# A change to a kernel

A Trainium2 kernel in raw Bass. Each change is traced through the code before it is run; then its result is given, and at the end why.

## The inputs

From the reference program:

~~~python
D_MODEL = 1024
BATCH = 1
SEQ = 128
DEPTH = 1
DEC_BATCH = 1
DEC_SEQ = 512
PAST_LEN = 128
GRID_W = 64
RET_HEADS = 4
RET_DK = 128
RET_DV = 256
RET_CHUNK = 128
HG_HEADS = 8
HG_DK = 128
HG_DV = 128
HG_CHUNK = 32
D_FF = 2816
N_MOD = 9
ROPE_BASE = 10000.0
EPS = 1e-6
RET_QK = RET_HEADS * RET_DK
RET_V = RET_HEADS * RET_DV
HG_KW = HG_HEADS * HG_DK
HG_VW = HG_HEADS * HG_DV
SPLITS = (RET_QK, RET_QK, RET_V, RET_V, HG_KW, HG_KW, HG_KW, HG_VW, HG_VW, D_MODEL, D_MODEL)
IN_WIDTH = sum(SPLITS)
kernel_name = 'hybrid_retention_hgrn2_diffusion_step'
_drawn_inputs = setup_inputs
def setup_inputs(seed: int = 0) -> dict:
    key = jax.random.key(seed)
    ks = jax.random.split(key, 24)
    f32 = jnp.float32
    def nrm(k, shape, scale):
        return jax.random.normal(k, shape, f32) * scale
    ret_base = jnp.asarray(np.log(2.0 ** (5.0 + np.arange(RET_HEADS)) - 1.0), f32)
    return {
        'x_prompt': nrm(ks[0], (BATCH, SEQ, D_MODEL), 1.0),
        'x_sample': nrm(ks[1], (DEC_BATCH, DEC_SEQ, D_MODEL), 1.0),
        'state_ret': nrm(ks[2], (DEC_BATCH, DEPTH, 2, RET_HEADS, RET_DK, RET_DV), 0.5),
        'state_hgrn': nrm(ks[3], (DEC_BATCH, DEPTH, 2, HG_HEADS, HG_DK, HG_DV), 0.5),
        'c': nrm(ks[4], (DEC_BATCH, D_MODEL), 1.0),
        'c_ctx': nrm(ks[5], (D_MODEL,), 1.0),
        'ada_w': nrm(ks[6], (DEPTH, D_MODEL, N_MOD * D_MODEL), 0.5 * D_MODEL ** -0.5),
        'ada_b': nrm(ks[7], (DEPTH, N_MOD * D_MODEL), 0.01),
        'norm_w': 1.0 + nrm(ks[8], (DEPTH, 3, D_MODEL), 0.01),
        'ffn1_w13': nrm(ks[9], (DEPTH, D_MODEL, 2 * D_FF), D_MODEL ** -0.5),
        'ffn1_w2': nrm(ks[10], (DEPTH, D_FF, D_MODEL), D_FF ** -0.5),
        'ffn2_w13': nrm(ks[11], (DEPTH, D_MODEL, 2 * D_FF), D_MODEL ** -0.5),
        'ffn2_w2': nrm(ks[12], (DEPTH, D_FF, D_MODEL), D_FF ** -0.5),
        'w_in': nrm(ks[13], (DEPTH, D_MODEL, IN_WIDTH), D_MODEL ** -0.5),
        'ret_decay': ret_base[None, None, :] + nrm(ks[14], (DEPTH, 2, RET_HEADS), 0.1),
        'hg_lb_logits': nrm(ks[15], (2, DEPTH + 1, HG_KW), 0.1),
        'hg_norm_w': 1.0 + nrm(ks[16], (DEPTH, HG_VW), 0.01),
        'w_ret_proj': nrm(ks[17], (DEPTH, RET_V, D_MODEL), RET_V ** -0.5),
        'w_hg_proj': nrm(ks[18], (DEPTH, HG_VW, D_MODEL), HG_VW ** -0.5),
        'w_o': nrm(ks[19], (DEPTH, D_MODEL, D_MODEL), D_MODEL ** -0.5),
        'final_norm_w': 1.0 + nrm(ks[20], (D_MODEL,), 0.01),
    }
def setup_inputs(seed=0):
    import zlib
    import numpy as np
    out = dict(_drawn_inputs(seed))
    spreads = {}
    factors = {'state_ret': 25.176,
     'state_hgrn': 31.125,
     'norm_w': 5.296,
     'hg_norm_w': 48.202,
     'final_norm_w': 34.274}
    for name, (base, spread) in spreads.items():
        noise = np.random.default_rng([zlib.crc32(name.encode()), seed]).standard_normal(out[name].shape)
        drawn = base * np.exp(spread * noise) if base else spread * noise
        out[name] = __import__('jax').numpy.asarray(drawn.astype(out[name].dtype))
    for name, factor in factors.items():
        out[name] = (out[name] * factor).astype(out[name].dtype)
    return out
~~~

## The kernel

This version passes the check below. Parts that the changes do not touch are left out, as marked.

~~~python
from contextlib import ExitStack
import numpy as np
import concourse.bass as bass
from concourse import mybir
F32 = mybir.dt.float32
F32R = mybir.dt.float32r
U32 = mybir.dt.uint32
ALU = mybir.AluOpType
ACT = mybir.ActivationFunctionType
P = 128
D_MODEL = 1024
KT = D_MODEL // P
CTX, LAT = 128, 512
T = CTX + LAT
# ... lines 15 to 17 left out
RET_HEADS, RET_DK, RET_DV = 4, 128, 256
HG_HEADS, HG_DK, HG_DV = 8, 128, 128
GRID_W = 64
ROPE_BASE = 10000.0
EPS = 1e-6
N_MOD = 9
LEVELS = 7
TINY = 2.0 ** -62
SH1, SC1, G1, SH2, SC2, G2, SH3, SC3, G3 = range(N_MOD)
# ... lines 27 to 32 stand in the diff
GATE_ADA = ((0, 7), (7, 14), (14, 20))
SLOTS = 3
CREDIT = 4
PHASES = []
for _f in (1, 2):
    if _f == 2:
# ... lines 39 to 44 left out
    for _c, _n in enumerate(FF_CHUNKS):
# ... lines 46 to 59 left out
class Stream:
    def __init__(self):
        self.phase, at, slots, sets, order = {}, 0, [0] * SLOTS, [0, 0], []
        for name, steps, slot, group in PHASES:
            self.phase[name] = (steps, slot, group, at, tuple(slots), tuple(sets))
            order += list(slot) * steps
            at += steps * len(slot)
            for s in slot:
# ... lines 68 to 71 left out
        for name, (steps, slot, _, base, _, _) in self.phase.items():
            for p in range(len(slot)):
                gaps = []
                for i in range(steps):
                    n = base + i * len(slot) + p
# ... lines 77 to 79 left out
    def index(self, name, p, i):
        _, slot, _, base, _, _ = self.phase[name]
        return base + i * len(slot) + p
# ... lines 83 to 86 left out
    def loads(self, name, p, i):
        _, slot, _, _, slots, _ = self.phase[name]
        return slots[slot[p]] + i * slot.count(slot[p]) + slot[:p].count(slot[p]) + 1
# ... lines 90 to 92 left out
ST = Stream()
class Ada:
# ... lines 95 to 101 left out
    def slot(self, name, at):
# ... lines 103 to 109 left out
C_NAMES = [("ada_b", 72), ("norm_w", 24), ("final_w", 8), ("hg_w", 8), ("lb", 32), ("decay", 8), ("kpos", 2)]
def shape_constants():
    s, t = np.arange(P)[:, None], np.arange(P)[None, :]
    ident = (s == t).astype(np.float32)
    q = RET_DK // 4
    freq = np.float32(ROPE_BASE) ** (-np.arange(q, dtype=np.float32) / np.float32(q))
    n = np.arange(LAT)
    row, col = (n // GRID_W).astype(np.float32), (n % GRID_W).astype(np.float32)
    ang = np.concatenate([freq[:, None] * row, freq[:, None] * row, freq[:, None] * col, freq[:, None] * col])
    ang = ang.astype(np.float32)
    cos = np.concatenate([np.ones((P, CTX), np.float32), np.cos(ang)], 1)
    sin = np.concatenate([np.zeros((P, CTX), np.float32), np.sin(ang)], 1)
    sin = np.where((np.arange(P) // q % 2 == 0)[:, None], -sin, sin).astype(np.float32)
    dist = np.abs(t - s).astype(np.float32)
    upper, lower = (t >= s).astype(np.float32), (t <= s).astype(np.float32)
    rows = np.stack([np.broadcast_to(t + 1, (P, P)), np.broadcast_to(P - t, (P, P))], 1).astype(np.float32)
    masks = np.zeros((P, LEVELS, P), np.uint32)
# ... lines 127 to 129 left out
    kpos = np.stack([P - 1 - np.arange(P), np.arange(P)], 1).astype(np.float32)
    return dict(ident=ident, cos=cos, sin=sin, dist=dist, upper=upper, lower=lower,
                rows=rows.reshape(P, 2 * P), masks=masks.reshape(P, LEVELS * P)), kpos
def build(nc, d):
    ctx = ExitStack()
    with ctx:
        def sb(name, shape, dt=F32, scope=ctx):
            return scope.enter_context(nc.sbuf_tensor(name, shape, dt))
        def sem(name):
            return ctx.enter_context(nc.semaphore(name))
# ... lines 140 to 144 left out
        small = {n: sb("in_" + n, [P, w]) for n, w in C_NAMES}
        mod = sb("mod", [P, N_MOD, KT, 2])
        ident, ones = sb("ident", [P, P]), sb("ones", [P, P])
# ... lines 148 to 151 left out
        c_row, ada_sum = sb("c_row", [P, 2, D_MODEL]), sb("ada_sum", [P, KT, 2])
        scope = ExitStack()
        ada_head = sb("ada_head", [P, HEAD_ADA, KT * P], F32, scope)
        scope.close()
        scope = ExitStack()
# ... lines 157 to 162 left out
        pair_raw = sb("pair_raw", [P, 2, 2 * D_MODEL], F32, stage)
        pair_sum = sb("pair_sum", [P, 4, D_MODEL // 2], F32, stage)
        stage.close()
        x_norm = sb("x_norm", [P, KT, T], F32, scope)
        ada_end = sb("ada_end", [P, 6 * D_MODEL - KT * T], F32, scope)
# ... lines 168 to 171 left out
        stage.close()
        rstd = sb("rstd", [P, T], F32, scope)
        z_bias = sb("z_bias", [P, 4, 2], F32, scope)
        stage = ExitStack()
        t_hi, t_lo = sb("t_hi", [P, 3, KT // 2, HT], F32R, stage), sb("t_lo", [P, 3, KT // 2, HT], F32R, stage)
        ada_raw = sb("ada_raw", [P, ADA_SLOTS, D_MODEL], F32, stage)
# ... lines 178 to 184 stand in the diff
        pair_p1 = log_ms[:, 0:HT]
        pair_dump = [t.rearrange("p a n -> p (a n)")[:, 0:D_MODEL] for t in pair_out]
        mixer = ExitStack()
        o_hg = sb("o_hg", [P, KT, T], F32, mixer)
        pre = sb("pre", [P, 6, T], F32, mixer)
        scope = ExitStack()
# ... lines 191 to 205 left out
        scope = ExitStack()
# ... lines 207 to 222 left out
        scope = ExitStack()
# ... lines 224 to 227 left out
        merged, merge_dump = sb("merged", [P, KT - 2, T], F32, scope), sb("merge_dump", [P, D_MODEL], F32, scope)
# ... lines 229 to 231 left out
        ret_dump = o_ret[:, 6:8, :].rearrange("p k t -> p (k t)")[:, 0:D_MODEL]
# ... lines 233 to 237 left out
        acc = [ctx.enter_context(nc.psum_tensor(f"acc{g}", [P, 2, 512], F32)) for g in range(2)]
        mix = [ctx.enter_context(nc.psum_tensor(f"mix{g}", [P, 2, 512], F32)) for g in range(2)]
        acc_v = [a[:, :, 0:HT] for a in acc]
        mix_v = [m[:, :, 0:HT] for m in mix]
        mix_r = [m[:].rearrange("p b n -> p (b n)") for m in mix]
# ... lines 243 to 246 left out
        evacuated = [sem(f"acc_evacuated{g}") for g in range(2)]
        mixed = [sem(f"mix_evacuated{g}") for g in range(2)]
        in_c, in_crow, in_small, in_tab = sem("in_c"), sem("in_crow"), sem("in_small"), sem("in_tab")
        in_more = sem("in_more")
        in_x = [sem(f"in_x{n}") for n in range(2)]
# ... lines 252 to 257 stand in the diff
        small_done, small_act = sem("small_done"), sem("small_act")
        coef_done, head_coef = sem("coef_done"), sem("head_coef")
        half_done, half_evac = sem("half_slab_done"), sem("half_evacuated")
        zhi_done, zlo_done, z_pad, z_used = sem("zhi_done"), sem("zlo_done"), sem("z_pad"), sem("z_used")
        z_out, z_full = sem("z_out"), sem("z_full")
        sq_done, sq_summed, rstd_done, log_done = sem("sq_done"), sem("sq_summed"), sem("rstd_done"), sem("log_done")
# ... lines 264 to 272 left out
        def load_slab(sp, name, p, i):
            slot = ST.phase[name][1][p]
            sp.wait_ge(split_done, ST.slot_clear(name, p, i))
            sp.dma_start(raw[:, slot, :], d["w"][ST.index(name, p, i)]).then_inc(loaded[slot], 16)
        def split_slab(pool, name, p, i):
            slot = ST.phase[name][1][p]
            pool.wait_ge(loaded[slot], 16 * ST.loads(name, p, i))
            pool.wait_ge(slab_done, ST.slot_clear(name, p, i))
            pool.sem_inc(pool_waited, 1)
            pool.tensor_scalar(w_hi[:, slot, :], raw[:, slot, :], 1.0, 1.0, ALU.mult, ALU.mult).then_inc(hi_done, 1)
            pool.wait_ge(hi_done, ST.index(name, p, i) + 1)
            pool.tensor_tensor(w_lo[:, slot, :], raw[:, slot, :], w_hi[:, slot, :].bitcast(F32),
                               ALU.subtract).then_inc(split_done, 1)
        def split_hi_act(act, name, p, i):
            slot = ST.phase[name][1][p]
            act.wait_ge(loaded[slot], 16 * ST.loads(name, p, i))
            act.wait_ge(slab_done, ST.slot_clear(name, p, i))
            wide = slice(0, FF_CHUNKS[0] * P if name in ("down10", "down20") else KT * P)
            act.activation(w_hi[:, slot, wide], raw[:, slot, wide], ACT.Copy).then_inc(hi_done, 1)
        def split_lo_dve(dve, name, p, i):
            slot = ST.phase[name][1][p]
            dve.wait_ge(hi_done, ST.index(name, p, i) + 1)
            wide = slice(0, FF_CHUNKS[0] * P if name in ("down10", "down20") else KT * P)
            dve.tensor_tensor(w_lo[:, slot, wide], raw[:, slot, wide], w_hi[:, slot, wide].bitcast(F32),
                              ALU.subtract).then_inc(split_done, 1)
        def products(pe, name, p, k, src_hi, src_lo, k_tiles=KT, banks=(0, 1)):
            _, slots, sets, _, _, _ = ST.phase[name]
            s, g = slots[p], sets[p]
            for n, (w, r) in enumerate(((w_hi, src_hi), (w_hi, src_lo), (w_lo, src_hi))):
                tile = r[k] if isinstance(r, list) else r[:, k, :]
                for b in banks:
                    last = pe.matmul(acc[g][:, b, 0:HT], w[:, s, k * P:(k + 1) * P], tile[:, b * HT:(b + 1) * HT],
# ... lines 305 to 316 left out
        def project_scaled(pe, name, n, use):
            z_hi, z_lo = Z_TILES[n]
            for p in range(Z_SLABS[n]):
# ... lines 320 to 324 left out
                for k in range(KT):
                    if p == 0:
                        pe.wait_ge(zlo_done, KT * (n - 1) + k + 1)
                    for m, (w, r) in enumerate(((w_hi, z_hi), (w_hi, z_lo), (w_lo, z_hi))):
                        for b in range(2):
                            wide = HT + 2 * b
                            last = pe.matmul(acc[g][:, b, 0:wide], w[:, s, k * P:(k + 1) * P], r[:, k, b * HT:b * HT + wide],
# ... lines 332 to 349 left out
                        norm_pe(pe, n, 0, use)
        def projected(eng, name, p, i):
            eng.wait_ge(slab_done, ST.after(name, p, i))
        def acc_read(eng, name, p, i):
            eng.wait_ge(evacuated[ST.phase[name][2][p]], ST.uses(name, p, i) + 1)
# ... lines 355 to 361 stand in the diff
            norm4 = [norm3[0], norm3[1] + 1]
        def mix_free(pe, g, n):
            pe.wait_ge(mixed[g], n)
        def load_ada(sp, name, i, spots):
# ... lines 366 to 405 stand in the diff
                if at == first:
                    dve.wait_ge(ada_moved, m + 1)
                else:
                    dve.wait_ge(ada_read, ADA_SLOTS + m)
                dve.wait_ge(ada_loaded[s], 16 * ADA.loads(name, i, at))
                for e in range(2):
                    product = dve.tensor_tensor_reduce(out=dump, in0=ada_raw[:, s, :], in1=c_row[:, e, :],
                                                       scale=1.0, scalar=0.0, op0=ALU.mult, op1=ALU.add,
                                                       accum_out=ada_sum[:, at - first, e:e + 1])
# ... lines 415 to 418 left out
            if spots[-1] == last:
# ... lines 420 to 422 left out
                ada_bias(dve, m + HEAD_ADA, count, ada_sum[:, 0:count, :]).then_inc(ada_moved, count)
# ... lines 424 to 454 left out
        def square_add(dve, n, k, b=None):
            dve.wait_ge(sq_done, sq_index(n, k, b) + 1)
            if k >= 4:
                dve.wait_ge(sq_added, add_index(n, k - 2, b) + 1)
            s = sq_sum[:, k % 2, span(b)]
            dve.tensor_tensor(s, s, square[:, k % 2, span(b)], ALU.add).then_inc(sq_added, 1)
        def norm_pe(pe, n, b, use):
            mix_free(pe, 1, use)
            odd = add_index(n, 5, b) + 1
            even = add_index(n, 6, b) + 1
            for step, (tile, counter, value) in enumerate(((sq_sum[:, 1, :], sq_added, odd), (sq_sum[:, 0, :], sq_added, even),
                                                           (square[:, 1, :], sq_done, sq_index(n, KT - 1, b) + 1))):
                pe.wait_ge(counter, value)
                for half in ((0, 1) if b is None else (b,)):
                    last = pe.matmul(mix[1][:, half, 0:HT], ones[:], tile[:, half * HT:(half + 1) * HT],
# ... lines 470 to 475 left out
        def norm_rstd_act(act, n, b=None):
            at = NORM[n, b]
            act.wait_ge(sq_summed, at + 1)
            act.activation(shaped(log_ms, b), mean_square(b), ACT.Ln, bias=eps[:, 0:1], scale=1.0 / D_MODEL).then_inc(log_done, 1)
            act.wait_ge(log_done, at + 1)
            act.activation(rstd[:, span(b)], log_ms[:, span(b)], ACT.Exp, scale=-0.5).then_inc(rstd_done, 1)
        def norm_newton_dve(dve, n, b, use):
# ... lines 483 to 485 left out
            dve.scalar_tensor_tensor(out=shaped(log_ms, b), in0=mean_square(b), scalar=D_MODEL * EPS, in1=shaped(rstd, b),
                                     op0=ALU.add, op1=ALU.mult).then_inc(mixed[1], 1)
            dve.wait_ge(mixed[1], use + (b or 0) + 1)
# ... lines 489 to 491 left out
            dve.scalar_tensor_tensor(out=r, in0=t, scalar=1.5, in1=r,
                                     op0=ALU.add, op1=ALU.mult).then_inc(rstd_done, 1)
            dve.wait_ge(rstd_done, at + 3)
        def scaled_dve(dve, n, k, b=None):
            for lo, hi, e in segments(b):
                last = dve.scalar_tensor_tensor(out=x_norm[:, k, lo:hi], in0=x[:, k, lo:hi],
                                                scalar=mod[:, 3 * n + 1, k, e:e + 1], in1=rstd[:, lo:hi],
                                                op0=ALU.mult, op1=ALU.mult)
            last.then_inc(xn_done, 1)
# ... lines 501 to 509 left out
        def tile_lo_dve(dve, n, k, b=None):
            dve.wait_ge(hhi_done, TILES[n, b] + k + 1)
            for lo, hi, e in segments(b):
                last = dve.scalar_tensor_tensor(out=h_lo[:, k, lo:hi], in0=x_norm[:, k, lo:hi],
                                                scalar=mod[:, 3 * n, k, e:e + 1], in1=h_hi[:, k, lo:hi].bitcast(F32),
                                                op0=ALU.add, op1=ALU.subtract)
            last.then_inc(hlo_done, 1)
# ... lines 517 to 552 left out
        def tail_stats_dve(dve, n, part, use):
# ... lines 554 to 558 left out
            dve.tensor_tensor(z_lo[:, :, T:T + 2], mod[:, 3 * n, :, :], z_hi[:, :, T:T + 2].bitcast(F32), ALU.subtract).then_inc(z_pad, 1)
# ... lines 560 to 569 left out
        def tail_stats_act(act, n):
            act.activation(Z_TILES[n][0][:, :, T:T + 2], mod[:, 3 * n, :, :], ACT.Copy).then_inc(z_pad, 1)
# ... lines 572 to 628 left out
        def scaled_uhi_act(act, j):
# ... lines 630 to 634 left out
            act.activation(u_hi[:, j, 0:T], u_full[:], ACT.Copy).then_inc(uhi_done, 1)
# ... lines 636 to 638 left out
        def norm3_dve(dve):
# ... lines 640 to 642 left out
            scaled_dve(dve, 2, 1)
            tile_lo_dve(dve, 2, 0)
            scaled_dve(dve, 2, 2)
            tile_lo_dve(dve, 2, 1)
            scaled_up_dve(dve, 0)
            split_lo_dve(dve, "up20", 3, 0)
            split_lo_dve(dve, "up20", 0, 1)
            for k in range(3, 6):
                scaled_dve(dve, 2, k)
                tile_lo_dve(dve, 2, k - 1)
# ... lines 653 to 655 left out
            for k in range(6, KT):
                scaled_dve(dve, 2, k)
                tile_lo_dve(dve, 2, k - 1)
            tile_lo_dve(dve, 2, KT - 1)
            scaled_up_dve(dve, 1)
            scaled_ulo_dve(dve, 1)
        def norm3_act(act):
            tail_stats_act(act, 2)
            act.preload_act_table_set("silu_and_others")
# ... lines 665 to 676 left out
        def norm4_dve(dve, use):
            name = LAST[3]
            for k in range(6):
                residual_tile(dve, name, k // 4, k % 4, G3)
                if k >= 3:
                    square_add(dve, 3, k - 1)
            residual_tile(dve, name, STEP, 2, G3, 0)
            square_add(dve, 3, 5)
            residual_tile(dve, name, STEP, 3, G3, 0)
            square_add(dve, 3, 6, 0)
# ... lines 687 to 690 left out
            square_add(dve, 3, 6, 1)
# ... lines 692 to 699 left out
        def norm4_act(act):
            act.preload_act_table_set("natural_log_exp_and_others")
# ... lines 702 to 704 left out
            square_act(act, 3, 7, 0)
            norm_rstd_act(act, 3, 0)
            square_act(act, 3, 6, 1)
            square_act(act, 3, 7, 1)
            norm_rstd_act(act, 3, 1)
        def head_act(act):
# ... lines 711 to 752 stand in the diff
            for e in range(2):
                for half in range(2):
# ... lines 755 to 762 stand in the diff
            for k in range(KT):
                pe.wait_ge(hlo_done, k + 1)
                for p in range(2):
                    products(pe, "up10", p, k, h_hi, h_lo)
        def up_act(act, f, c):
            name = f"up{f}{c}"
            act.preload_act_table_set("silu_and_others")
            with act.Fori(1 if name == "up20" else 0, FF_CHUNKS[c] // 2) as i:
                for half in range(2):
# ... lines 772 to 776 left out
                    act.activation(u_hi[:, j, 0:T], u_full[:], ACT.Copy).then_inc(uhi_done, 1)
        def up_dve(dve, f, c, base):
# ... lines 779 to 789 left out
            with dve.Fori(first, last) as i:
                for half in range(2):
                    half_step(i, half)
                    ada_tiles(dve, name, 2 * (i - first) + half if first else 2 * i + half, (0, 1), 0, 1, head_dump[:])
            half_step(last, 0)
            ada_tiles(dve, name, 2 * (last - first), (0, 1), 0, 1, head_dump[:])
# ... lines 796 to 816 left out
        def pair_bank(kind, j):
            if kind == "P1":
                return mix[1][:, j % 2, 0:HT]
            tile, bank = {"P2": (acc[0], 0), "P6": (acc[0], 1), "P5": (acc[1], 0), "P7": (acc[1], 1),
                          "P3": (mix[0], 0), "P4": (mix[0], 1)}[kind]
# ... lines 822 to 834 left out
        def load_pairs(sp, q, then=None):
# ... lines 836 to 858 left out
        def pair_hi_act(act, q, j, kind):
# ... lines 860 to 868 left out
            slot, lo = pair_half(q, kind, j)
            act.activation(w_hi[:, slot, lo:lo + HALF_W], pair_weight(j, kind), ACT.Copy).then_inc(pair_hi, 1)
        def pair_lo_dve(dve, q, j, kind):
# ... lines 872 to 874 left out
            slot, lo = pair_half(q, kind, j)
            dve.tensor_tensor(w_lo[:, slot, lo:lo + HALF_W], pair_weight(j, kind),
                              w_hi[:, slot, lo:lo + HALF_W].bitcast(F32), ALU.subtract).then_inc(pair_lo, 1)
        def pair_product(pe, q, j, kind):
            slot, lo = pair_half(q, kind, j)
# ... lines 880 to 918 left out
        def pair_c11_dve(dve, q, j):
# ... lines 920 to 924 left out
            dve.tensor_tensor(pair_quarters(j)[:, :, 0, :], both(pair_p1), acc_v[0], ALU.add).then_inc(c11_out, 1)
        def pair_u3_dve(dve, q, j):
            dve.wait_ge(pair_done, pair_at(q, "P7", j) + 1)
            dve.wait_ge(c11_out, PAIRS * q + j + 1)
            dve.tensor_tensor(pair_quarters(j)[:, :, 1, :], both(pair_out[j % 2][:, 2, :]), acc_v[1], ALU.add).then_inc(u3_out, 1)
        def pair_c12_dve(dve, q, j):
# ... lines 931 to 933 left out
            dve.tensor_tensor(pair_out[j % 2][:, 1:3, :], pair_quarters(j)[:, :, 1, :], mix_v[0], ALU.add).then_inc(c12_out, 1)
            dve.wait_ge(c12_out, m + 1)
            last = pair_out[j % 2][:, 3, :]
            dve.tensor_tensor(last, last, acc[1][:, 0, 0:HT], ALU.add).then_inc(c22_out, 1)
# ... lines 938 to 948 left out
        def pair_p1_act(act, q, j):
# ... lines 950 to 953 left out
            act.activation(pair_p1, mix[1][:, j % 2, 0:HT], ACT.Copy).then_inc(p1_out, 1)
# ... lines 955 to 957 left out
        def pair_uhi_act(act, q, j):
            act.wait_ge(pair_gated, PAIRS * q + j + 1)
            act.activation(halves(u_hi[:, j, 0:T]), pair_linear(j), ACT.Copy).then_inc(uhi_done, 1)
# ... lines 961 to 1041 left out
        def token_sums_act(act, f):
            act.wait_ge(hlo_done, TILES[2 * f - 2, None] + KT)
            for k in range(HALF_K):
                for tile in (k, HALF_K + k):
                    for lo, hi, e in segments(None):
                        last = act.activation(x_norm[:, tile, lo:hi], x_norm[:, tile, lo:hi], ACT.Identity,
                                              bias=mod[:, 6 * f - 6, tile, e:e + 1])
# ... lines 1049 to 1051 left out
            for n in range(KT - 2):
                split_hi_act(act, name, (n + 2) % 4, (n + 2) // 4)
                if n in TOKEN_SUMS:
# ... lines 1055 to 1057 left out
                    act.activation(h_hi[:, k, HT:T], t_sum[:, 3, :], ACT.Copy).then_inc(t_hi_done, 1)
# ... lines 1059 to 1118 left out
        def make_scale(dve, n):
# ... lines 1120 to 1122 left out
            dve.scalar_tensor_tensor(out=sc, in0=sc, scalar=1.0, in1=nw, op0=ALU.add, op1=ALU.mult).then_inc(coef_done, 1)
# ... lines 1124 to 1165 left out
        def small_chain_act(act):
# ... lines 1167 to 1169 left out
            act.activation(gam_tmp[:, 0, :], gam_tmp[:, 0, :], ACT.Exp, scale=-1.0).then_inc(small_act, 1)
# ... lines 1171 to 1192 left out
        def hg_evac(act, h, p):
# ... lines 1194 to 1204 left out
            act.activation(halves(pre[:, p, :]), acc_v[g], ACT.Copy).then_inc(evacuated[g], 1)
        def hg_start_act(act, h, squares=None, evac=None):
# ... lines 1207 to 1213 left out
            for src, dst, sc in order + ((O_, out_sig, 1.0),):
# ... lines 1215 to 1223 left out
                act.activation(dst[:], pre[:, src, :], ACT.Sigmoid, scale=sc).then_inc(hg_sig, 1)
# ... lines 1225 to 1227 left out
            for n, (g, after) in enumerate(((g_f, squares), (g_b, evac))):
                act.wait_ge(hg_gate, 2 * h + n + 1)
                act.activation(g[:], g[:], ACT.Ln, bias=lb[:, bass.ds(KT * n + h, 1)]).then_inc(hg_ln, 1)
# ... lines 1231 to 1235 left out
        def hg_act(act, m, h, next_evac, slabs):
# ... lines 1237 to 1240 left out
            act.activation(v_tok[:].rearrange("p c t -> p (c t)"), mix_r[0][:, 0:T], ACT.Copy).then_inc(mixed[0], 1)
# ... lines 1242 to 1260 left out
            for n in range(2):
                act.wait_ge(hg_ktok, 2 * m + n + 1)
                act.activation(k_tok[:, n].rearrange("p c t -> p (c t)"), mix_r[n][:, 0:4 * P],
                               ACT.Copy).then_inc(mixed[n], 1)
# ... lines 1265 to 1278 left out
            act.activation(halves(o_sq[:]), mix_v[1], ACT.Ln, bias=eps[:, 0:1], scale=1.0 / HG_DV).then_inc(mixed[1], 1)
            act.wait_ge(mixed[1], Uses.hg[1] + HG1 * (m + 1))
            act.activation(o_rstd[:], o_sq[:], ACT.Exp, scale=-0.5).then_inc(hg_rstd, 1)
# ... lines 1282 to 1324 left out
        def hg_score_read(dve, m, u):
            dve.wait_ge(hg_lev, (LEVELS + 1) * m + u + 1)
            flat = att[:].rearrange("p c t -> p (c t)")
            if u == 0:
                dve.tensor_copy(flat, mix_r[0][:, 0:T]).then_inc(mixed[0], 1)
            else:
                g, before = (u - 1) % 2, (u - 1) // 2
                dve.wait_ge(mixed[g], (Uses.hg[0] + HG0 * m + 2 if g == 0 else Uses.hg[1] + HG1 * m + 1) + before)
                mask = masks[:, u - 1, :].unsqueeze(1).to_broadcast([P, NT, P])
                dve.sem_inc(dve_waited, 1)
                dve.copy_predicated(att[:], mask, tiles5(mix_r[u % 2][:, 0:T])).then_inc(mixed[u % 2], 1)
        def hg_start_dve(dve, h):
# ... lines 1337 to 1340 left out
            def keys(at):
# ... lines 1342 to 1348 left out
                dve.tensor_tensor(k_sum[:], k_f[:], k_b[:], ALU.add).then_inc(hg_qk, 1)
# ... lines 1350 to 1355 left out
        def hg_sums_dve(dve, h):
# ... lines 1357 to 1367 left out
            dve.tensor_tensor(tiles5(k_b[:]), p_b[:, :, 0:P], tiles5(k_b[:]), ALU.add).then_inc(hg_keyed, 1)
# ... lines 1369 to 1371 left out
        def hg_dve(dve, m, h, slabs):
# ... lines 1373 to 1390 left out
            dve.tensor_copy(s_fin[:, 1, :], mix[1][:, 1, 0:P]).then_inc(hg_fin, 1)
# ... lines 1392 to 1407 left out
            dve.scalar_tensor_tensor(out=o_gated[:], in0=mix_r[0][:, 0:T], scalar=small["hg_w"][:, bass.ds(m, 1)],
                                     in1=out_gate[:], op0=ALU.mult, op1=ALU.mult).then_inc(mixed[0], 1)
            dve.wait_ge(mixed[0], Uses.hg[0] + HG0 * (m + 1))
# ... lines 1411 to 1445 left out
        def hg_out_pe(pe, m):
            pe.wait_ge(hg_state, 6 * m + 6)
            pe.wait_ge(mixed[1], Uses.hg[1] + HG1 * m + 4)
# ... lines 1449 to 1513 left out
        def ret_tables_act(act):
            act.wait_ge(tab_in, 16 * 4)
            for n in range(RET_HEADS):
# ... lines 1517 to 1520 left out
                act.activation(e_mat[n][:, 1, :], dist, ACT.Exp, scale=log_gam[:, RET_HEADS + n:RET_HEADS + n + 1]).then_inc(rt_exp, 1)
        def ret_tables_dve(dve):
# ... lines 1523 to 1526 left out
            for n in range(RET_HEADS):
                dve.wait_ge(rt_tmp, 2 + n + 1)
                dve.tensor_tensor(d_mat[:, n, :], e_mat[n][:, 0, :], e_mat[n][:, 1, :], ALU.add).then_inc(rt_dmat, 1)
        def ret_evac(act, h, p):
# ... lines 1531 to 1545 left out
            func, scale = (ACT.Silu if p >= G0_ else ACT.Copy), (float(RET_DK) ** -0.5 if p == K_ else 1.0)
            act.activation(halves(r_pre[:, p, :]), acc_v[g], func, scale=scale).then_inc(evacuated[g], 1)
# ... lines 1548 to 1553 left out
        def ret_v_act(act, m):
            act.wait_ge(rt_out, 2 * m + 1)
            for e in range(2):
                act.wait_ge(rt_vt, 2 * m + e + 1)
                act.activation(r_v[:, :, e, :], tiles5(mix_r[e][:, 0:T]), ACT.Copy).then_inc(mixed[e], 1)
# ... lines 1559 to 1568 left out
        def ret_act(act, m, h):
# ... lines 1570 to 1574 left out
            else:
                act.wait_ge(rt_kq, 2 * RET_HEADS)
                gate_evac(act, 0, 0, 0)
                for k in range(HG_EARLY):
                    if k == 2:
                        act.wait_ge(rt_qdec, 2 * RET_HEADS)
                        act.wait_ge(mixed[0], Uses.ret[0] + RT0 * m + 2)
# ... lines 1582 to 1584 left out
                    act.activation(hg_hi[k], o_hg[:, k, :], ACT.Copy).then_inc(part_hi, 1)
# ... lines 1586 to 1596 left out
            act.activation(halves(r_tmp[:, 0, :]), mix_v[0], ACT.Ln, bias=eps[:, 0:1], scale=1.0 / RET_DV).then_inc(mixed[0], 1)
            act.wait_ge(mixed[0], Uses.ret[0] + RT0 * (m + 1))
            act.activation(r_tmp[:, 1, :], r_tmp[:, 0, :], ACT.Exp, scale=-0.5).then_inc(rt_rstd, 1)
# ... lines 1600 to 1610 left out
        def ret_turn_dve(dve, m):
# ... lines 1612 to 1615 left out
            for w, (p, dst) in enumerate(((K_, 0), (Q2_, 1))):
# ... lines 1617 to 1621 left out
                dve.tensor_tensor(r_rot[:, dst, :], r_rot[:, dst, :], r_tmp[:, w, :], ALU.add).then_inc(rt_kq, 1)
        def ret_dve(dve, m, last):
# ... lines 1624 to 1630 left out
            dve.tensor_tensor(r_att[:], tiles5(mix_r[0][:, 0:T]), d_mat[:, bass.ds(m, 1), :].to_broadcast([P, NT, P]),
                              ALU.mult).then_inc(mixed[0], 1)
# ... lines 1633 to 1636 left out
            dve.tensor_scalar(r_ktok[:, 1, 1:4, :], kt5[:, 2:5, :], k_decay[:, bass.ds(RET_HEADS + m, 1)], None,
                              ALU.mult).then_inc(mixed[1], 1)
# ... lines 1639 to 1645 left out
            for n in range(3):
                for w in range(2):
# ... lines 1648 to 1652 left out
                    dve.scalar_tensor_tensor(out=r_srun[:, w, n, :], in0=old,
                                             scalar=c_decay[:, bass.ds(RET_HEADS * w + m, 1)],
                                             in1=kv, op0=ALU.mult, op1=ALU.add).then_inc(rt_state, 1)
# ... lines 1656 to 1660 left out
            for e in range(2):
                dve.wait_ge(rt_osq, 2 * m + e + 1)
                acc_read(dve, "ret", G0_ + e, m)
                dve.tensor_tensor(r_pre[:, G0_ + e, :], mix_r[e][:, 0:T], r_pre[:, G0_ + e, :], ALU.mult).then_inc(mixed[e], 1)
            dve.wait_ge(mixed[1], Uses.ret[1] + RT1 * (m + 1))
            dve.wait_ge(mixed[0], Uses.ret[0] + RT0 * (m + 1))
# ... lines 1667 to 1676 left out
        def ret_scores_pe(pe, m):
            pe.wait_ge(rt_kq, 2 * m + 2)
            mix_free(pe, 0, Uses.ret[0] + RT0 * m + 1)
# ... lines 1680 to 1683 left out
            mix_free(pe, 1, Uses.ret[1] + RT1 * m + 1)
            for c in range(NT):
                cols = slice(c * P, (c + 1) * P)
                last = pe.transpose(mix_r[1][:, cols], r_rot[:, 0, cols], ident[:])
            last.then_inc(rt_kt, 1)
        def ret_kv_pe(pe, m):
            tiles = ((0, 1, 2, 3), (0, 2, 3, 4))
            for w in (1, 0):
                mix_free(pe, 1, Uses.ret[1] + RT1 * m + 2)
                if w == 0:
                    mix_free(pe, 0, Uses.ret[0] + RT0 * m + 2)
                for j, c in enumerate(tiles[w]):
# ... lines 1696 to 1712 left out
        def ret_ss_pe(pe, m):
            pe.wait_ge(rt_osq, 2 * m + 2)
            mix_free(pe, 0, Uses.ret[0] + RT0 * m + 3)
            for b in range(2):
                for e in range(2):
                    last = pe.matmul(mix[0][:, b, 0:HT], ones[:], r_tmp[:, e, b * HT:(b + 1) * HT],
# ... lines 1719 to 1725 left out
        def merge_dve(dve, i, odd):
            acc_read(dve, *branch_slab(1, i, odd))
            dve.tensor_tensor(merged_tile(2 * i + odd), sig_buf[:, 2 * odd, :], sig_buf[:, 2 * odd + 1, :],
                              ALU.add).then_inc(merge_done, 1)
# ... lines 1730 to 1737 left out
        def merged_tile(n):
            return sig_buf[:, 2 * (n % 2), :] if isinstance(n, int) and n >= KT - 2 else merged[:, n, :]
        def merged_lo(dve, k):
            dve.wait_ge(part_hi, 2 * KT + k + 1)
            dve.tensor_tensor(h_lo[:, k, 0:T], merged_tile(k), h_hi[:, k, 0:T].bitcast(F32), ALU.subtract).then_inc(part_lo, 1)
        block = ctx.enter_context(nc.Block())
# ... lines 1744 to 1770 stand in the diff
                for p in range(4):
                    load_slab(sp, "up10", p, i)
                    if p % 2:
                        load_ada(sp, "up10", 2 * i - 1 + p // 2, (0, 1))
            for i in range(KT // 4):
                for p in range(4):
# ... lines 1777 to 1830 left out
        def _(pool):
            pool.sem_inc(split_done, CREDIT)
            for name, steps, slots, _ in PHASES:
# ... lines 1834 to 1837 left out
                elif name == "up10":
# ... lines 1839 to 1874 left out
        def _(pe):
# ... lines 1876 to 1878 left out
            pe.sem_inc(mixed[0], 1)
            pe.sem_inc(mixed[1], 1)
            pe.wait_ge(ones_set, 1)
            pe.wait_ge(silu_col_done, 1)
            mix_free(pe, 0, Uses.norm1[0])
            head_pe(pe)
            for c in range(len(FF_CHUNKS)):
                ff_pe(pe, 1, c, u_base(1, c), Uses.norm2[1])
            pe.wait_ge(in_tab, 16)
            project_scaled(pe, "hg", 1, Uses.norm2[1])
# ... lines 1889 to 1934 left out
            for k in range(KT):
                project(pe, "wo", k % 4, k // 4, h_hi, h_lo, tiles_done=(part_lo, 2 * KT) if k == 0 else None)
            for c in range(len(FF_CHUNKS)):
                ff_pe(pe, 2, c, u_base(2, c), Uses.norm4[1])
            norm_pe(pe, 3, 1, Uses.norm4[1])
# ... lines 1940 to 1953 stand in the diff
            down11_act(act)
            pair_act(act, 1)
            act.wait_ge(coef_done, 2)
            norm2_act(act)
            act.preload_act_table_set("sigmoid_and_others")
# ... lines 1959 to 1976 left out
            for k in range(HG_EARLY, KT):
                act.activation(hg_hi[k], o_hg[:, k, :], ACT.Copy).then_inc(part_hi, 1)
            for k in range(KT):
                act.activation(ret_hi_tiles[k], o_ret[:, k, :], ACT.Copy).then_inc(part_hi, 1)
# ... lines 1981 to 1984 left out
            for k in range(KT):
                act.wait_ge(merge_done, k + 2)
                act.activation(h_hi[:, k, 0:T], merged_tile(k), ACT.Copy).then_inc(part_hi, 1)
# ... lines 1988 to 1993 left out
            norm4_act(act)
        @block.vector
        def _(dve):
            for credited, n in ((ulo_done, 1), (hg_out, 1), (rt_out, 1), (merge_done, 1), (ada_read, ADA_SLOTS),
                                (ada_moved, 1)):
# ... lines 1999 to 2007 stand in the diff
            for q in range(2):
                down_dve(dve, 1, q)
                pair_dve(dve, q)
            make_scale(dve, 1)
            dve.wait_ge(coef_done, 2)
# ... lines 2013 to 2052 left out
            norm4_dve(dve, Uses.norm4[1])
def _tiles(w):
    kt, n = w.shape[0] // P, w.shape[1] // P
    return w.reshape(kt, P, n, P).transpose(2, 1, 0, 3).reshape(n, P, kt * P)
def _columns(v):
    return np.ascontiguousarray(v.reshape(-1, P).T)
def _down(w2, c):
    lo = sum(FF_CHUNKS[:c]) * P
    part = _tiles(w2[lo:lo + FF_CHUNKS[c] * P])
    return np.pad(part, ((0, 0), (0, 0), (0, KT * P - part.shape[2])))
def _up(w13, c):
    t = _tiles(w13)
    n = D_FF // P
    lo = sum(FF_CHUNKS[:c])
    ab = np.stack([t[lo:lo + FF_CHUNKS[c]], t[n + lo:n + lo + FF_CHUNKS[c]]], 1)
    return ab.reshape(-1, P, KT * P)
def kernel(**inputs):
    import concourse.bacc as bacc
    from concourse.bass_utils import run_bass_kernel_spmd
    a = {k: np.asarray(v) for k, v in inputs.items()}
    win = _tiles(a["w_in"][0])
    cuts = np.cumsum([0, 512, 512, 1024, 1024, 1024, 1024, 1024, 1024, 1024, 1024, 1024]) // P
    rq, rk, rv, rg, hq, hff, hfb, hi, hog, gr, gh = [win[cuts[n]:cuts[n + 1]] for n in range(11)]
    hg = np.stack([hff, hfb, hq, hog, hi], 1).reshape(-1, P, KT * P)
    ret = np.stack([rk, rq, rv[0::2], rv[1::2], rg[0::2], rg[1::2]], 1).reshape(-1, P, KT * P)
    gates = np.stack([gh, gr], 1)
    steps = (KT // 2, 4, P, KT * P)
    gates = gates.reshape(steps)
    branches = np.stack([_tiles(a["w_hg_proj"][0]).reshape(KT // 2, 2, P, KT * P),
                         _tiles(a["w_ret_proj"][0]).reshape(KT // 2, 2, P, KT * P)], 1).reshape(steps)
    gate = np.concatenate([gates[0], np.concatenate([branches[:-1], gates[1:]], 1).reshape(-1, P, KT * P), branches[-1]], 0)
    stream, pairs = [], []
    for f in (1, 2):
        if f == 2:
            stream += [hg, ret, gate, _tiles(a["w_o"][0])]
        for c in range(len(FF_CHUNKS)):
            up = _up(a[f"ffn{f}_w13"][0], c)
            if c:
                pairs.append(up.reshape(-1, 2, P, KT * P)[:, ::-1].transpose(0, 2, 1, 3).reshape(-1, P, 2 * KT * P))
            else:
                stream.append(up)
            stream.append(_down(a[f"ffn{f}_w2"][0], c))
    tables, kpos = shape_constants()
    x = np.concatenate([a["x_prompt"][0], a["x_sample"][0]], 0)
# ... lines 2097 to 2104 stand in the diff
        "s_ret": np.ascontiguousarray(a["state_ret"][0, 0].transpose(1, 2, 0, 3)),
        "in_c": np.concatenate([a["c_ctx"], a["c"][0]])[None],
        "in_ada_b": _columns(a["ada_b"][0]),
        "in_norm_w": _columns(a["norm_w"][0]),
        "in_final_w": _columns(a["final_norm_w"]),
        "in_hg_w": _columns(a["hg_norm_w"][0]),
        "in_lb": _columns(a["hg_lb_logits"]),
        "in_decay": np.ascontiguousarray(np.broadcast_to(a["ret_decay"][0].reshape(1, 8), (P, 8))),
# ... lines 2113 to 2124 left out
    y = r["y_dram"].transpose(1, 0, 2).reshape(D_MODEL, T).T
    out_ret = r["out_ret_dram"].transpose(2, 0, 1, 3)[None, None]
    out_hg = r["out_hg_dram"].transpose(2, 0, 1, 3)[None, None]
    return (np.ascontiguousarray(y[:CTX])[None], np.ascontiguousarray(y[CTX:])[None],
            np.ascontiguousarray(out_ret), np.ascontiguousarray(out_hg))
~~~

## The check

Each version is built for the chip and then run in the instruction-level simulator with its race detector on. The run must end, and the outputs must be finite and agree with the reference within bounds. A version can fail by a data race, a semaphore race, a deadlock, NaN or inf, wrong values, a read of memory that it has not written, or a refusal by the build. The simulator fills memory that was never written with NaN and refuses most reads of bytes that still belong to an earlier tile.

## Change 1, to the kernel above

~~~diff
--- before.py
+++ after.py
@@ -27,6 +27,7 @@
 FF_CHUNKS = (6, 8, 8)
 ADA_SLOTS = 2
 HEAD_ADA = 2 * KT
+HEAD_TURN = 3
 ADA_PLAN = (("up10", 5, 2), ("up11", 1, 2), ("down11", 1, 12),
             ("ret", RET_HEADS - 1, 2), ("gmid", 1, 20), ("up20", 3, 2))
 DOWN_ADA = (0, 1, 3, 4, 6, 8, 10, 11, 12)
@@ -178,7 +179,7 @@
         stage.close()
         sq_sum = sb("sq_sum", [P, 2, T], F32, scope)
         c_col = sb("c_col", [P, KT, 2], F32, scope)
-        head_dump = sb("head_dump", [P, D_MODEL], F32, scope)
+        head_dump, head_row = sb("head_dump", [P, D_MODEL], F32, scope), sb("head_row", [P, 2, D_MODEL], F32, scope)
         scope.close()
         t_sum = square[:].rearrange("p a (b n) -> p (a b) n", b=2)
         pair_out = [pair_out[0][:], t_sum]
@@ -252,6 +253,7 @@
         ada_head_loaded = [sem(f"ada_head_loaded{m}") for m in range(HEAD_ADA)]
         ada_head_read, head_added = sem("ada_head_read"), sem("head_added")
         ada_pe_done, silu_col_done = sem("ada_pe_done"), sem("silu_col_done")
+        head_rows, head_copied = sem("head_rows"), sem("head_copied")
         ones_set, silu_done = sem("ones_set"), sem("silu_done")
         ada_loaded = [sem(f"ada_loaded{s}") for s in range(ADA_SLOTS)]
         ada_half, ada_read, ada_moved = sem("ada_half"), sem("ada_read"), sem("ada_moved")
@@ -355,7 +357,7 @@
         HG0, HG1, RT0, RT1 = 7, 6, 4, 3
         class Uses:
             norm1 = [1, 1]
-            norm2 = [norm1[0] + 1, norm1[1] + 1]
+            norm2 = [norm1[0] + 1, norm1[1] + 2]
             hg = [norm2[0], norm2[1] + 1]
             ret = [hg[0] + HG0 * HG_HEADS, hg[1] + HG1 * HG_HEADS]
             norm3 = [ret[0] + RT0 * RET_HEADS, ret[1] + RT1 * RET_HEADS]
@@ -366,40 +368,42 @@
             for at in spots:
                 m, slot = ADA.tile(name, i, at), ADA.slot(name, at)
                 sp.wait_ge(ada_read, m + 1)
-                sp.dma_start(ada_raw[:, slot, :], d["ada"][KT + m]).then_inc(ada_loaded[slot], 16)
+                sp.dma_start(ada_raw[:, slot, :], d["ada"][m]).then_inc(ada_loaded[slot], 16)
         def ada_bias(dve, first, count, sums):
             out = mod[:].rearrange("p a k e -> p (a k) e")[:, bass.ds(first, count), :]
             bias = small["ada_b"][:, bass.ds(first, count)].unsqueeze(2).to_broadcast([P, count, 2])
             return dve.tensor_tensor(out, sums, bias, ALU.add)
-        head_mod = mix[0][:, 0, 0:2 * KT].rearrange("p (k e) -> p k e", e=2)
-        head_prod = (ada_end, head_dump)
-        def head_scale_pe(pe, tile):
-            pe.wait_ge(ada_head_loaded[KT + tile], 16)
+        head_out = {SH1: acc[1], SC1: mix[0]}
+        head_mod = {n: mix[1][:, 1, 2 * KT * n:2 * KT * (n + 1)].rearrange("p (k e) -> p k e", e=2) for n in (SH1, SC1)}
+        def head_row_pe(pe, n, k):
+            pe.wait_ge(ada_head_loaded[KT * n + k], 16)
+            for b in range(2):
+                last = pe.matmul(head_out[n][0:2, b, :], c_col[:, k, :], ada_head[:, KT * n + k, b * 512:(b + 1) * 512],
+                                 start=(k == 0), stop=(k == KT - 1))
+            if k == KT - 1:
+                last.then_inc(head_rows, 1)
+        def head_turn_pe(pe, n):
+            pe.wait_ge(head_copied, 2 - n)
             for k in range(KT):
-                last = pe.matmul(head_mod[:, tile, :], ada_head[:, KT + tile, k * P:(k + 1) * P], c_col[:, k, :],
-                                 start=(k == 0), stop=(k == KT - 1))
+                last = pe.transpose(head_mod[n][:, k, :], head_row[0:2, n, k * P:(k + 1) * P], ident[0:2, 0:2])
             last.then_inc(ada_pe_done, 1)
-        def head_shift_dve(dve, tile):
-            dve.wait_ge(ada_head_loaded[tile], 16)
-            if tile:
-                dve.wait_ge(ada_head_read, tile)
-            for e in range(2):
-                last = dve.tensor_tensor_reduce(out=head_prod[e][:], in0=ada_head[:, tile, :], in1=c_row[:, e, :],
-                                                scale=1.0, scalar=0.0, op0=ALU.mult, op1=ALU.add,
-                                                accum_out=ada_sum[:, tile, e:e + 1])
-            last.then_inc(ada_head_read, 1)
-        def head_shifts(dve):
-            dve.wait_ge(ada_head_read, KT)
-            bias = small["ada_b"][:, 0:KT].unsqueeze(2).to_broadcast([P, KT, 2])
-            dve.tensor_tensor(mod[:, SH1, :, :], ada_sum[:], bias, ALU.add).then_inc(head_coef, 1)
+        def head_copy_act(act, n):
+            act.wait_ge(head_rows, 2 - n)
+            copy = act.activation(head_row[0:2, n, :].rearrange("p (b f) -> p b f", b=2), head_out[n][0:2, :, :], ACT.Copy)
+            copy.then_inc(head_copied, 1)
         def head_scales(dve):
-            dve.wait_ge(ada_pe_done, KT)
+            dve.wait_ge(ada_pe_done, 1)
             bias = small["ada_b"][:, KT:2 * KT].unsqueeze(2).to_broadcast([P, KT, 2])
-            dve.tensor_tensor(mod[:, SC1, :, :], head_mod, bias, ALU.add).then_inc(mixed[0], 1)
+            dve.tensor_tensor(mod[:, SC1, :, :], head_mod[SC1], bias, ALU.add).then_inc(mixed[0], 1)
             dve.wait_ge(mixed[0], Uses.norm2[0])
             sc, nw = mod[:, SC1, :, :], small["norm_w"][:, 0:KT].unsqueeze(2).to_broadcast([P, KT, 2])
             dve.scalar_tensor_tensor(out=sc, in0=sc, scalar=1.0, in1=nw, op0=ALU.add, op1=ALU.mult).then_inc(head_coef, 1)
-            dve.wait_ge(head_coef, 2)
+            dve.wait_ge(head_coef, 1)
+        def head_shifts(dve):
+            dve.wait_ge(ada_pe_done, 2)
+            bias = small["ada_b"][:, 0:KT].unsqueeze(2).to_broadcast([P, KT, 2])
+            dve.tensor_tensor(mod[:, SH1, :, :], head_mod[SH1], bias, ALU.add).then_inc(mixed[1], 1)
+            dve.wait_ge(mixed[1], Uses.norm2[1])
         def ada_tiles(dve, name, i, spots, first, last, dump):
             for at in spots:
                 m, s = ADA.tile(name, i, at), ADA.slot(name, at)
@@ -711,42 +715,34 @@
             act.preload_act_table_set("natural_log_exp_and_others")
             for k in range(KT):
                 square_act(act, 0, k)
+            norm_rstd_act(act, 0)
+            head_copy_act(act, SC1)
             split_hi_act(act, "up10", 0, 0)
-            norm_rstd_act(act, 0)
             split_hi_act(act, "up10", 1, 0)
-            act.wait_ge(head_coef, 1)
+            head_copy_act(act, SH1)
+            act.wait_ge(mixed[1], Uses.norm2[1])
             for k in range(KT):
                 tile_hi_act(act, 0, k)
             split_hi_act(act, "up10", 2, 0)
         def head_dve(dve):
-            head_shift_dve(dve, 0)
-            head_shift_dve(dve, 1)
-            for k in range(2, 4):
-                square_add(dve, 0, k)
-            head_shift_dve(dve, 2)
-            head_shift_dve(dve, 3)
-            for k in range(4, 7):
+            for k in range(2, 7):
                 square_add(dve, 0, k)
             dve.wait_ge(sq_done, KT)
             dve.wait_ge(sq_added, add_index(0, 5, None) + 1)
             dve.tensor_tensor(sq_sum[:, 1, :], sq_sum[:, 1, :], square[:, 1, :], ALU.add).then_inc(head_added, 1)
-            for tile in range(4, 7):
-                head_shift_dve(dve, tile)
-            split_lo_dve(dve, "up10", 0, 0)
             norm_newton_dve(dve, 0, None, Uses.norm1[1])
-            head_shift_dve(dve, 7)
-            split_lo_dve(dve, "up10", 1, 0)
+            head_scales(dve)
+            for k in range(KT):
+                scaled_dve(dve, 0, k)
+                if k in (3, 6):
+                    split_lo_dve(dve, "up10", k // 4, 0)
             head_shifts(dve)
-            head_scales(dve)
-            scaled_dve(dve, 0, 0)
-            for k in range(1, KT):
-                scaled_dve(dve, 0, k)
-                tile_lo_dve(dve, 0, k - 1)
-            tile_lo_dve(dve, 0, KT - 1)
+            for k in range(KT):
+                tile_lo_dve(dve, 0, k)
             split_lo_dve(dve, "up10", 2, 0)
         def head_pe(pe):
-            for k in range(5):
-                head_scale_pe(pe, k)
+            for k in range(KT):
+                head_row_pe(pe, SC1, k)
             mix_free(pe, 1, Uses.norm1[1])
             pe.wait_ge(sq_added, add_index(0, 6, None) + 1)
             pe.wait_ge(head_added, 1)
@@ -755,8 +751,13 @@
                     last = pe.matmul(mix[1][:, half, 0:HT], ones[:], sq_sum[:, e, half * HT:(half + 1) * HT],
                                      start=(e == 0), stop=(e == 1))
             last.then_inc(sq_summed, 1)
-            for k in range(5, KT):
-                head_scale_pe(pe, k)
+            for k in range(KT):
+                head_row_pe(pe, SH1, k)
+                if k == HEAD_TURN:
+                    pe.wait_ge(in_tab, 16)
+                    mix_free(pe, 1, Uses.norm1[1] + 1)
+                    head_turn_pe(pe, SC1)
+            head_turn_pe(pe, SH1)
             for p in range(2):
                 pe.wait_ge(split_done, ST.after("up10", p, 0))
                 pe.wait_ge(evacuated[ST.phase["up10"][2][p]], ST.uses("up10", p, 0))
@@ -1744,27 +1745,30 @@
         @block.sync
         def _(sp):
             sp.dma_start(c_col[:].rearrange("p k e -> p (k e)"), d["in_ccol"]).then_inc(in_c, 16)
-            def head_tile(k):
-                sp.dma_start(ada_head[:, KT + k, :], d["ada_pe"][k]).then_inc(ada_head_loaded[KT + k], 16)
-                sp.dma_start(ada_head[:, k, :], d["ada"][k]).then_inc(ada_head_loaded[k], 16)
+            def head_load(n, k):
+                sp.dma_start(ada_head[:, KT * n + k, :], d["ada_head"][n, k]).then_inc(ada_head_loaded[KT * n + k], 16)
             def x_part(n):
                 sp.dma_start(x[:, 4 * n:4 * n + 4, :], d["x"][:, 4 * n:4 * n + 4, :]).then_inc(in_x[n], 16)
-            head_tile(0)
-            head_tile(1)
+            for k in range(2):
+                head_load(SC1, k)
             x_part(0)
-            head_tile(2)
-            head_tile(3)
+            for k in range(2, 4):
+                head_load(SC1, k)
             x_part(1)
-            head_tile(4)
-            head_tile(5)
+            for k in range(4, KT):
+                head_load(SC1, k)
+            for k in range(4):
+                head_load(SH1, k)
             load_slab(sp, "up10", 0, 0)
-            head_tile(6)
+            for k in range(4, 6):
+                head_load(SH1, k)
             load_slab(sp, "up10", 1, 0)
-            head_tile(7)
+            for k in range(6, KT):
+                head_load(SH1, k)
             load_slab(sp, "up10", 2, 0)
+            sp.dma_start(c_row[:].rearrange("p e k -> p (e k)"), d["in_c"].to_broadcast([P, 2 * D_MODEL])).then_inc(in_crow, 16)
             for n, w in C_NAMES[2:]:
                 sp.dma_start(small[n][:], d["in_" + n]).then_inc(in_more, 16)
-            sp.dma_start(ident[:], d["ident"]).then_inc(in_tab, 16)
             load_slab(sp, "up10", 3, 0)
             load_ada(sp, "up10", 0, (0, 1))
             for i in range(1, FF_CHUNKS[0] // 2):
@@ -1940,14 +1944,15 @@
         @block.scalar
         def _(act):
             act.sem_inc(states_out, 16)
-            act.dma_start(c_row[:].rearrange("p e k -> p (e k)"), d["in_c"].to_broadcast([P, 2 * D_MODEL])).then_inc(in_crow, 16)
+            act.dma_start(ident[:], d["ident"]).then_inc(in_tab, 16)
             for n, w in C_NAMES[:2]:
                 act.dma_start(small[n][:], d["in_" + n]).then_inc(in_small, 16)
             act.wait_ge(in_c, 16)
             act.activation(c_col[:], c_col[:], ACT.Silu).then_inc(silu_col_done, 1)
+            head_act(act)
+            act.preload_act_table_set("silu_and_others")
             act.wait_ge(in_crow, 16)
             act.activation(c_row[:], c_row[:], ACT.Silu).then_inc(silu_done, 1)
-            head_act(act)
             up_act(act, 1, 0)
             token_sums_act(act, 1)
             pair_act(act, 0)
@@ -1999,9 +2004,9 @@
                 dve.sem_inc(credited, n)
             dve.memset(eps[:], EPS)
             dve.memset(ones[:], 1.0).then_inc(ones_set, 1)
-            dve.wait_ge(silu_done, 1)
             dve.wait_ge(in_small, 16 * 2)
             head_dve(dve)
+            dve.wait_ge(silu_done, 1)
             up_dve(dve, 1, 0, u_base(1, 0))
             make_gate(dve, 0)
             dve.wait_ge(coef_done, 1)
@@ -2097,8 +2102,8 @@
     arrays = {
         "w": np.concatenate(stream, 0),
         "wp": np.ascontiguousarray(np.concatenate(pairs, 0)),
-        "ada": np.delete(a["ada_w"][0].T.reshape(-1, P, D_MODEL), np.arange(KT, 2 * KT), 0),
-        "ada_pe": _tiles(a["ada_w"][0][:, KT * P:2 * KT * P]),
+        "ada": a["ada_w"][0].T.reshape(-1, P, D_MODEL)[HEAD_ADA:],
+        "ada_head": a["ada_w"][0][:, :2 * D_MODEL].reshape(KT, P, 2, D_MODEL).transpose(2, 0, 1, 3),
         "in_ccol": np.stack([_columns(a["c_ctx"]), _columns(a["c"][0])], 2).reshape(P, 2 * KT),
         "x": np.ascontiguousarray(x.T.reshape(KT, P, T).transpose(1, 0, 2)),
         "s_hg": np.ascontiguousarray(a["state_hgrn"][0, 0].transpose(1, 2, 0, 3)),
~~~

### Trace

1. Hunks in order.
- `HEAD_TURN = 3` is added.
- `head_row` [P,2,1024] F32 (8 KiB) is added after `head_dump`.
- Semaphores `head_rows` and `head_copied` are added.
- `Uses.norm2[1]` rises from 2 to 3.
- `load_ada` index changes from `KT + m` to `m`.
- The head helpers are replaced: rows accumulate in `mix[0]` (SC1) and `acc[1]` (SH1), ACT copies them to `head_row`, PE transposes them into `mix[1]` bank 1, and DVE adds the bias.
- `head_act`, `head_dve` and `head_pe` are reordered.
- SP loads change to `head_load`. `c_row` moves to the SP queue and `ident` to the ACT queue.
- The `c_row` Silu and the `silu_done` wait move after the head.
- Host arrays `ada` and `ada_head` change.

2. Host layout. `ada_w[0][:, :2048].reshape(8,128,2,1024).transpose(2,0,1,3)` gives [n,k,p,col], with row k*128+p and column n*1024+col. `c_col[p,k,e]` holds element k*128+p. The matmul gives out[e,col], and column k*128+p turns to `mod[p,n,k,e]`. That matches `SH1=0, SC1=1`. The old `ada` deleted tiles 8..15, so index 8+m was true tile 16+m. The new slice `[HEAD_ADA:]` at m is also 16+m. Both agree.

3. Operand legality. Each row matmul has stationary [128,2], moving [128,512] and output [0:2, b, 0:512], which is 2048 B, exactly one bank. There are two such per k, in separate banks, each with `start` at k=0 and `stop` at k=7. The transpose takes [2,128] with identity [2,2] and writes [128,2] fp32. All start at partition 0. The ACT copy has 4-byte dtypes and reads PSUM partitions 0:2, which were written. `head_row[0:2]` is written before PE reads it, through `head_copied`.

4. Does `head_row` land on a live tile? The closed stage held `t_hi` (15360 B), `t_lo` (15360 B) and `ada_raw` from 30720 B. The new set is 5120 + 64 + 4096 + 8192 = 17472 B, below 30720, so `ada_raw` stays clear. `t_hi` and `t_lo` belong to work after the up10 phase, and PE's last `head_row` read is before it. This scope total is below the earlier stage's 38912 B.

5. Does writing `x_norm` early hit `ada_head` tiles 0..7, which are still in use for SH1? `ada_head` spans 65536 B from the scope base. `x_norm` lies 20480 B below `ada_end`. The earlier version dumped products into `ada_end` from its first shift while tiles of both halves were still being loaded and read, so in a passing kernel `ada_end` starts at 65536 or later. Then `x_norm` starts at 45056 or later, which is tile 11 and up, all SC1. `scaled_dve` follows `dve.wait_ge(ada_pe_done, 1)`, which follows every SC1 matmul. `h_hi` and `h_lo` follow `mixed[1]` at 3, after all tiles. This closes.

6. Counts for `mixed[1]`: PE credit 1, Newton 2 (`wait use+0+1 = 2`), `head_shifts` 3. PE's `mix_free(pe, 1, 2)` is met by Newton. ACT's wait and DVE's wait for 3 are met by shifts only. `mixed[0]`: credit 1, `head_scales` 2, and `Uses.norm2[0]` = 2. `head_coef` becomes 1 and is waited at 1. `head_rows`: SC1 gives 1 and SH1 gives 2, against waits `2 - n` of 1 and 2. `head_copied` and `ada_pe_done` have the same pattern. Apart from PE's credits, each counter has one incrementing queue in this section.

7. Deadlock?
- PE SC1 rows need only DMAs, `ones_set`, `silu_col_done` and PE's own `mixed[0]` credit. The square sums need DVE's adds, which no longer depend on shifts.
- ACT then runs Ln and Exp, and copies SC1 after `head_rows` 1. DVE Newton gives `mixed[1]`=2.
- PE at k=3 waits `in_tab` 16 (issued first on the ACT queue), `mixed[1]` 2 and `head_copied` 1. All are reachable.
- DVE runs `head_scales`, then scaled 0..3, and `split_lo` of p=0 (3//4=0) needs `hi_done` 1. At k=6, 6//4=1 needs `hi_done` 2. ACT gives both before its SH1 copy.
- PE k=7 gives `head_rows` 2, ACT copies, PE turns SH1, and DVE reaches `head_shifts`.
- ACT then waits `mixed[1]` 3. No cycle is visible.

8. `acc[1]` reuse: the SH1 rows are read by ACT, and PE waits `head_copied` 2 before it starts up10 products. `mix[0]` is read by ACT before `head_copied` 1, and PE waits for that. Mean square in `mix[1]`: Newton's `mixed[1]` increment precedes the first turn, and the visible `rstd_done` chain puts the Ln earlier. Newton's own `rstd_done` waits are in left-out lines.

9. `mix[1]` bank 1 after the first turn. `head_mod[SH1]` is columns 0..15 and `head_mod[SC1]` is columns 16..31 of the same bank. DVE reads SC1 in `dve.tensor_tensor(mod[:, SC1, :, :], head_mod[SC1], bias, ALU.add).then_inc(mixed[0], 1)`. PE later transposes SH1 into that bank on all four quadrants. Is the read ordered before those writes? The only wait in `head_turn_pe(pe, SH1)` is `head_copied` at 2. That comes from ACT, whose preceding waits are `head_rows` 2, the up10 slab loads and the first slab clears. None is an increment made by `head_scales`. `mixed[0]`=2 follows the read, but PE does not wait on it here. The last four rows wait only on `ada_head_loaded`, and the SP loads ahead of them need only first slab credits. No semaphore path joins DVE's read to PE's write.

10. Is disjointness of columns enough? The Trainium skill's PSUM page says a TensorE write against a VectorE read in one bank and quadrant collides even on disjoint columns, and tells authors to guard by bank × quadrant. In time there is a gap: PE still has k=4..7, eight matmuls of 512 columns, plus an ACT copy. DVE waits on `ada_pe_done` 1 immediately, so a real overlap is unlikely in a typical run. The order is nonetheless absent. The data of SC1 survives the transposes, since `first_mm` clears bits and not bytes, so values would be right.

11. Remaining places. `c_row` is loaded on SP with `in_crow`, ACT waits 16 before the Silu, and DVE waits `silu_done` before `up_dve`. The Silu table is preloaded after the Ln/Exp section. `ident` is also read later under `pe.wait_ge(in_tab, 16)`. `load_ada` begins with read credit 2, enough for m=0 and 1. All close.

12. Weighing: arithmetic, counts, overlays and progress hold. The single fault is the unordered same-bank pair of step 9, possible rather than certain on timing, and harmful only if bank conflicts are judged by ordering. The forecast is a data race of the PSUM bank kind, with a clean pass a close alternative.

Verdict before the run: it fails with a data race (chance of passing: 42 in 100).

### Result

The version failed with a data race.

~~~text
PsumBankConflict: PSUM bank conflict (core 0): PE WRITE(mix1) and the earlier DVE READ(mix1) both use PSUM bank 7, partitions 0-31, and nothing orders them: the earlier instruction is DVE instruction #12 and engine PE is only synchronized with DVE instructions through #9.
Prior Instruction I-13188 : DVE TensorTensor wait:S[ada_pe_done]>=1 out=[dt.float32@mod_set+16:[[144, 128], [1, 16]]] in=[dt.float32@mix1_set+528:[[1024, 128], [1, 16]], dt.float32@in_ada_b_set+8:[[72, 128], [1, 8], [0, 2]]] op=AluOpType.add  update:S[mix_evacuated0]++1
Current Instruction I-1503 :  PE Matmult wait:S[head_copied]>=2 out=[dt.float32@mix1_set+512:[[1024, 128], [1, 2]]] in=[dt.float32@ident_set:[[128, 2], [1, 2]], dt.float32@head_row_set:[[2048, 2], [1, 128]]] start_tensor_calc=True stop_tensor_calc=True is_transpose=True tile_size=(32, 128) tile_position=(0, 0) 
~~~

## Trying a fix

Step 9 found this fault: DVE #12 is the `head_scales` bias add reading `mix1` columns 16 to 31, and the PE instruction is the first SH1 transpose, waiting only on `head_copied` 2. PE must also wait for that read's `mixed[0]` increment, value 2.

~~~diff
--- before.py
+++ after.py
@@ -758,4 +758,5 @@
                     mix_free(pe, 1, Uses.norm1[1] + 1)
                     head_turn_pe(pe, SC1)
+            mix_free(pe, 0, Uses.norm2[0])
             head_turn_pe(pe, SH1)
             for p in range(2):
~~~

`mixed[0]` goes from credit 1 to 2 only when the bias add has read SC1, so the wait orders all SH1 transposes behind it. `head_scales` needs only `ada_pe_done` 1, which PE gave at `k == HEAD_TURN`, so no cycle arises and no count changes. The remaining risk is a second fault behind the first, in the moved loads, the overlaid `x_norm` and `head_row`, or left-out waits. Chance of passing: 80 in 100.

The patched version passed the check.

The run confirms that the wait orders PE's SH1 transposes behind the bias add's read and leaves no deadlock; the patched version was not run on a chip. The patch cures the fault: it waits for the very increment that the read makes. It gives up only the overlap of the second turn with that bias add. The wait could also stand inside `head_turn_pe`, for SH1 alone.

## Why change 1 failed

The rule, from the Trainium skill's PSUM page: two engines that touch one PSUM bank and quadrant need an order between them, even on disjoint columns.

Before the change no second turn existed. The shifts were summed by DVE into `ada_sum` and never went through PSUM, and DVE read the scales out of `mix[0]` only after `dve.wait_ge(ada_pe_done, KT)`, when all their matmuls had finished.

A chip would be harmed if the accesses overlapped: the skill gives `PSUM_COLLISION` and wrong read data. Overlap looks unlikely in time, not run.

The trace in hindsight. The forecast was right. Step 9 decided it. Step 12 is false in "harmful only if bank conflicts are judged by ordering": by the skill's PSUM page an actual overlap raises an error and can return wrong data, whatever the checker judges. For the same reason "so values would be right" in step 10 holds only while the accesses do not overlap. The result settles that doubt for the checker: order alone decides, whatever the timing gap of step 10. Step 5 inferred the place of `ada_end` from the passing kernel, since lines in that scope are left out; the patched version passed with that overlay unchanged. Step 8 is loose in "Newton's own `rstd_done` waits are in left-out lines": the last of them, `dve.wait_ge(rstd_done, at + 3)`, is printed; left out are lines before Newton's first read of the mean square and lines between its `mixed[1]` wait and its last operation.

To carry over. When two transposed results share a PSUM bank and quadrant in disjoint columns and another engine reads the first without waiting for the second, check that PE's second write waits on an increment that follows that read, or give the results different banks.
